# A change to a kernel

A Trainium2 kernel in raw Bass. Each change is traced through the code before it is run; then its result is given, and at the end why.

## The inputs

From the reference program:

~~~python
D_MODEL = 2048
BATCH = 1
SEQ = 2048
DEPTH = 1
CHUNK = 64
MEM_TOKENS = 256
MIX_WIDTH = D_MODEL
A_HEAD_DIM = 64
A_WIDTH = MIX_WIDTH // 2
A_HEADS = A_WIDTH // A_HEAD_DIM
A_KV_HEADS = max(1, A_HEADS // 8)
A_GROUP = A_HEADS // A_KV_HEADS
A_KV_WIDTH = A_KV_HEADS * A_HEAD_DIM
WINDOW = 128
WINDOW_CHUNKS = WINDOW // CHUNK
A_KEYS = WINDOW_CHUNKS * CHUNK
CONV_WIDTH = MIX_WIDTH // 4
CONV_TAPS = 3
MEM_HEADS = 4
MEM_WIDTH = MIX_WIDTH - A_WIDTH - CONV_WIDTH
MEM_HEAD_DIM = MEM_WIDTH // MEM_HEADS
N_BUCKETS = 32
MAX_DISTANCE = WINDOW
EPS = 1e-6
SPLIT_SIZES = (A_WIDTH, A_KV_WIDTH, A_KV_WIDTH, A_WIDTH,
               CONV_WIDTH, CONV_WIDTH, CONV_WIDTH, CONV_WIDTH,
               MEM_WIDTH, MEM_WIDTH)
IN_WIDTH = sum(SPLIT_SIZES)
kernel_name = "hymba_style_swa_sink_shortconv_memxattn_layer"
_drawn_inputs = setup_inputs
def setup_inputs(seed: int = 0) -> dict:
    key = jax.random.key(seed)
    ks = jax.random.split(key, 16)
    f32 = jnp.float32
    x = jax.random.normal(ks[0], (BATCH, SEQ, D_MODEL), f32)
    mem = jax.random.normal(ks[1], (BATCH, MEM_TOKENS, D_MODEL), f32)
    ln_gain = 1.0 + 0.02 * jax.random.normal(ks[2], (DEPTH, D_MODEL), f32)
    w_in = jax.random.normal(ks[3], (DEPTH, D_MODEL, IN_WIDTH), f32) * D_MODEL ** -0.5
    q_norm_a = 1.0 + 0.02 * jax.random.normal(ks[4], (DEPTH, A_HEAD_DIM), f32)
    k_norm_a = 1.0 + 0.02 * jax.random.normal(ks[5], (DEPTH, A_HEAD_DIM), f32)
    sinks = 0.5 * jax.random.normal(ks[6], (DEPTH, A_HEADS), f32)
    conv_w = jax.random.normal(ks[7], (DEPTH, CONV_TAPS, CONV_WIDTH), f32) * CONV_TAPS ** -0.5
    mem_ln_gain = 1.0 + 0.02 * jax.random.normal(ks[8], (DEPTH, D_MODEL), f32)
    w_mem_kv = jax.random.normal(ks[9], (DEPTH, D_MODEL, 2 * MEM_WIDTH), f32) * D_MODEL ** -0.5
    q_norm_m = 1.0 + 0.02 * jax.random.normal(ks[10], (DEPTH, MEM_HEAD_DIM), f32)
    k_norm_m = 1.0 + 0.02 * jax.random.normal(ks[11], (DEPTH, MEM_HEAD_DIM), f32)
    w_out = jax.random.normal(ks[12], (DEPTH, MIX_WIDTH, D_MODEL), f32) * MIX_WIDTH ** -0.5
    rel_bias = 0.5 * jax.random.normal(ks[13], (N_BUCKETS, A_HEADS), f32)
    return {"x": x, "mem": mem, "ln_gain": ln_gain, "w_in": w_in,
            "q_norm_a": q_norm_a, "k_norm_a": k_norm_a, "sinks": sinks, "conv_w": conv_w,
            "mem_ln_gain": mem_ln_gain, "w_mem_kv": w_mem_kv, "q_norm_m": q_norm_m,
            "k_norm_m": k_norm_m, "w_out": w_out, "rel_bias": rel_bias}
def setup_inputs(seed=0):
    import zlib
    import numpy as np
    out = dict(_drawn_inputs(seed))
    spreads = {}
    factors = {'ln_gain': 4.698,
     'q_norm_a': 57.51,
     'k_norm_a': 49.679,
     'sinks': 8.0,
     'mem_ln_gain': 41.3,
     'q_norm_m': 40.006,
     'k_norm_m': 40.375,
     'rel_bias': 8.0}
    for name, (base, spread) in spreads.items():
        noise = np.random.default_rng([zlib.crc32(name.encode()), seed]).standard_normal(out[name].shape)
        drawn = base * np.exp(spread * noise) if base else spread * noise
        out[name] = __import__('jax').numpy.asarray(drawn.astype(out[name].dtype))
    for name, factor in factors.items():
        out[name] = (out[name] * factor).astype(out[name].dtype)
    return out
~~~

## The kernel

This version passes the check below. Parts that the changes do not touch are left out, as marked.

~~~python
import itertools
import math
from contextlib import ExitStack
import numpy as np
import concourse.bass as bass
from concourse import mybir
F32 = mybir.dt.float32
F32R = mybir.dt.float32r
ALU = mybir.AluOpType
ACT = mybir.ActivationFunctionType
AX = mybir.AxisListType
P = 128
# ... lines 13 to 15 left out
A_HEAD, A_KV = 64, 2
# ... lines 17 to 22 left out
TOK = 512
GROUPS = SEQ // TOK
KT = D // P
TT = TOK // P
CHUNKS = TOK // CHUNK
SLOT = 1024
HALF = SLOT // 2
KV_SLOTS, SB_SLOTS = 4, 8
Q_A, KV_A, G_A, B_C, C_C, X_C, G_C, Q_M, G_M = 0, 1024, 1280, 2304, 2816, 3328, 3840, 4352, 4864
TOKEN_BLOCKS = ("KV", "QA0", "QA1", "QM")
BLOCKS = ["KV", "QA0", "QA1", "QM", "C", "X", "B"]
COLUMN = {"KV": KV_A, "QM": Q_M, "QA0": Q_A, "QA1": Q_A + 512, "C": C_C, "X": X_C, "B": B_C}
GROUP_SLOTS = KV_SLOTS + SB_SLOTS * (len(BLOCKS) - 1)
MEM_SLOTS = 2 * SB_SLOTS
OUT_BASE = MEM_SLOTS + GROUPS * GROUP_SLOTS
USES = len(BLOCKS)
MEM_USES = 2
MEM_DONE = 2
DONE = 3 * USES
# ... lines 42 to 72 left out
for _j, _b in enumerate(BLOCKS):
    _s += KV_SLOTS if _b == "KV" else SB_SLOTS
# ... lines 75 to 100 left out
PAIRS = 8
# ... lines 102 to 148 left out
def program(nc, x, mem, ln_gain, w_in, q_norm_a, k_norm_a, sinks, conv_w, mem_ln_gain, w_mem_kv,
# ... lines 150 to 154 left out
    with ctx:
        def sb(name, shape, dt=F32):
            return ctx.enter_context(nc.sbuf_tensor(name, shape, dt))
        def bank(name, shape):
            return ctx.enter_context(nc.psum_tensor(name, shape, F32))
        def sem(name):
            return ctx.enter_context(nc.semaphore(name))
        mix_at = -(-nc.sbuf_base // 32) * 32
        mix_hi = sb("mix_hi", [P, KT, TOK], F32R)
        mix_lo = sb("mix_lo", [P, KT, TOK], F32R)
        ungated = nc.alloc_sbuf_tensor_at("ungated", [P, KT, TOK], F32, offset=mix_at)
        early = nc.alloc_sbuf_tensor_at("early", [P, KT, TOK], F32, offset=mix_at + KT * TOK * 4)
        xt_at = -(-nc.sbuf_base // 32) * 32
        xt = sb("xt", [P, D])
        vals_at = -(-nc.sbuf_base // 32) * 32
        vals = sb("vals", [P, CHUNKS, A_KV, 2, A_HEAD], F32R)
        h_at = -(-nc.sbuf_base // 32) * 32
        h_hi = sb("h_hi", [P, KT, TOK], F32R)
        h_lo = sb("h_lo", [P, KT, TOK], F32R)
        x_low = nc.alloc_sbuf_tensor_at("x_low", [P, KT, TOK], F32, offset=h_at)
        half_top = nc.alloc_sbuf_tensor_at("half_top", [P, KT, TOK], F32,
# ... lines 176 to 183 stand in the diff
        keys = sb("keys", [P, A_KV, CHUNK + TOK])
        s_sum = nc.alloc_sbuf_tensor_at("s_sum", [P, 2, 512], F32, offset=keys_at)
        bias = sb("bias", [P, 8, KEYS])
        v_carry = sb("v_carry", [P, 2 * P])
        u3_at = -(-nc.sbuf_base // 32) * 32
        mem_k = sb("mem_k", [P, M_HEADS, MEM])
        mem_v_at = -(-nc.sbuf_base // 32) * 32
        mem_v = sb("mem_v", [P, 2, 512])
        p1 = xt[:, :].rearrange("p (t c) -> p t c", t=TT)
        u2 = nc.alloc_sbuf_tensor_at("u2", [P, TT, 512], F32, offset=vals_at)
        u3 = nc.alloc_sbuf_tensor_at("u3", [P, TT, 512], F32, offset=u3_at)
        ring_at = -(-nc.sbuf_base // 32) * 32
        probs = sb("probs", [P, 2, 512])
        squares = nc.alloc_sbuf_tensor_at("squares", [P, D], F32, offset=ring_at)
# ... lines 198 to 201 left out
        a_hi = nc.alloc_sbuf_tensor_at("a_hi", [P, 4, 512], F32R, offset=ring_at)
        a_lo = nc.alloc_sbuf_tensor_at("a_lo", [P, 4, 512], F32R, offset=ring_at + 4 * 512 * 4)
        a_hi_0 = nc.alloc_sbuf_tensor_at("a_hi_0", [P, 4, 512], F32R, offset=stage_at)
        a_lo_0 = nc.alloc_sbuf_tensor_at("a_lo_0", [P, 4, 512], F32R, offset=xt_at)
        ident = sb("ident", [P, P])
        minus_half = sb("minus_half", [P, 16])
        vec_rows = nc.alloc_sbuf_tensor_at("vec_rows", [VECS, P], F32, offset=mem_v_at)
# ... lines 209 to 235 left out
        acc = [bank(f"acc{b}", [P, 512]) for b in range(4)]
# ... lines 237 to 256 left out
        half_used = sem("half_used")
        dense_done = sem("dense_done")
        bank_free = [sem(f"bank_free{b}") for b in range(4)]
# ... lines 260 to 262 left out
        dve_low = sem("dve_low")
        first_in = [sem(f"first_in{i}") for i in range(TT)]
        x_squares = sem("x_squares")
        x_meaned = sem("x_meaned")
        x_scaled = sem("x_scaled")
        x_rstd = sem("x_rstd")
        x_turned = sem("x_turned")
        x_flipped = sem("x_flipped")
        x_hi = sem("x_hi")
        x_free = sem("x_free")
# ... lines 273 to 278 stand in the diff
        q_turned = sem("q_turned")
        q_out = [sem(f"q_out{kind}") for kind in range(3)]
        q_in = [sem(f"q_in{kind}") for kind in range(3)]
        k_squared = sem("k_squared")
        k_summed = sem("k_summed")
        k_meaned = sem("k_meaned")
        k_rstd = sem("k_rstd")
        k_normed = sem("k_normed")
        k_turned = sem("k_turned")
        k_ready = sem("k_ready")
# ... lines 289 to 334 left out
        OUT_DONE = GROUPS * 3 * USES + MEM_DONE
        def lows_of(count):
            return 2 * count - sum(1 for n in DVE_LOWS if n < count)
        def first_low_stands(eng, count):
            eng.wait_ge(lo_ready, lows_of(count) + 1)
        def second_low_stands(eng, count):
            if count in DVE_LOWS:
                eng.wait_ge(dve_low, DVE_LOWS.index(count) + 1)
            else:
                eng.wait_ge(lo_ready, lows_of(count) + 2)
        def product_stands(eng, r, i, t):
            n = r * len(PRODUCTS) + i
            if t < 3:
                eng.wait_ge(dense_done, OUT_DONE + 3 * n + t + 1)
            else:
                eng.wait_ge(half_used, 2 * (OUT_BASE + PRODUCT_SLOTS * (n + 1)))
        def product_banks(r, i):
            one, other = (ps_s, ps_t, ps_z, ps_o), acc
# ... lines 353 to 404 left out
        def out_block(r, token_half, column_half):
            row, col = (r // 4) * 1024 + 512 * token_half, (r % 2) * 1024 + 512 * column_half
            return slice(row, row + 512), slice(col, col + 512)
        def sums_stand(eng, done, b, slots):
            if b < 3:
                eng.wait_ge(dense_done, done + b + 1)
            else:
                eng.wait_ge(half_used, 2 * slots)
# ... lines 413 to 416 left out
        def q_blocks(kind):
            return slice(12, 16) if kind == 2 else slice(4 * kind, 4 * kind + 4)
# ... lines 419 to 422 left out
        def a_query(a, c, p):
            rows = slice(64 * (p // 2), 64 * (p // 2) + 64)
# ... lines 425 to 428 left out
        def h_fetch(eng, group, kq, to, landed):
            eng.dma_start(to.rearrange("p (x y) -> p x y", y=4 * 32),
# ... lines 431 to 452 left out
        def low_load(eng, kq):
            eng.wait_ge(half_used, 2 * OUT_BASE - 16 + 4 * kq + 4)
# ... lines 455 to 471 left out
        def _(sp):
# ... lines 473 to 505 left out
            for i, src in enumerate((q_norm_a, k_norm_a)):
                sp.dma_start(vec_rows[NORMS + i:NORMS + i + 1, :].rearrange("o (h d) -> o h d", h=2),
                             src.unsqueeze(1).broadcast_to([1, 2, A_HEAD])).then_inc(vecs_in, 16)
# ... lines 509 to 537 left out
            for g in range(GROUPS):
                base = g * GROUP_SLOTS + MEM_SLOTS
# ... lines 540 to 583 left out
        def _(pool):
# ... lines 585 to 591 left out
            def low(slot_mod, count):
                for half in range(1 if count in DVE_LOWS else 2):
                    at = 2 * (slot_mod % 2) + half
                    pool.wait_ge(hi_ready, 2 * count + half + 1)
                    nc.gpsimd.tensor_tensor(w_lo[:, at, :],
                                            raw[:, slot_mod, HALF * half:HALF * half + HALF],
                                            w_hi[:, at, :].bitcast(F32),
                                            ALU.subtract).then_inc(lo_ready, 1)
# ... lines 600 to 602 left out
            def query_root(g, kind, part):
                cols = slice(16 * part, 16 * part + 16)
                rsqrt(q_scale[:, cols], q_mean[:, cols], 16, q_meaned, g * 3 + kind + 1, q_rstd)
            def h_low(g, k):
                pool.wait_ge(x_hi, HIGH_QUADS + KT + g * KT + k + 1)
                nc.gpsimd.tensor_tensor(in_32s(h_lo[:, k, :]), x_row(h_buffer(k // 4), k),
                                        in_32s(h_hi[:, k, :].bitcast(F32)),
                                        ALU.subtract).then_inc(x_free, 1)
            def t_sum(g, n, first):
                done = 4 * (SB_SLOTS * g + n)
                b11, b12, b21, b22 = (stage[:, c, :] for c in range(4))
                if first == 0:
                    pool.wait_ge(t_in, 32 * (SB_SLOTS * g + n + 1))
                    nc.gpsimd.tensor_tensor(b11, b12, b11, ALU.subtract).then_inc(t_step, 1)
                    nc.gpsimd.tensor_tensor(b12, b22, b12, ALU.subtract).then_inc(t_step, 1)
                else:
                    pool.wait_ge(t_step, done + 2)
                    nc.gpsimd.tensor_tensor(b22, b22, b11, ALU.subtract).then_inc(t_step, 1)
                    pool.wait_ge(t_step, done + 3)
                    nc.gpsimd.tensor_tensor(b21, b21, b22, ALU.subtract).then_inc(t_step, 1)
# ... lines 623 to 635 left out
            for g in range(GROUPS):
                base = g * GROUP_SLOTS + MEM_SLOTS
# ... lines 638 to 655 left out
            def add_resid(r, to, t, made, loaded):
                pool.wait_ge(sums_read, reads_of(r) + made)
                pool.wait_ge(stage_in, 64 * nth_pair(r) + loaded)
                nc.gpsimd.tensor_tensor(to[:, t, :], to[:, t, :], stage[:, t, :],
                                        ALU.add).then_inc(resid_added, 1)
            def mix(r, block, first, end):
                quarter, rows = gated_rows(r, block)
                gates = {"c11": stage, "c22": u3, "c21": p1, "c12": u2}[block]
                if first == 0:
                    pool.wait_ge(half_in[quarter + 4 * (block[1] == "2")], 16 * (r // 4) + 16)
                for t in range(first, end):
                    pool.wait_ge(silu_ready, 16 * nth_pair(r) + MIXED_COUNT[block] + t + 1)
                    to = rows[:, 4 * quarter + t, :]
                    nc.gpsimd.tensor_tensor(to, gates[:, t, :], to, ALU.mult).then_inc(mixed, 1)
# ... lines 670 to 687 left out
        def _(act):
# ... lines 689 to 694 left out
            for b in (2, 3):
                act.sem_inc(bank_free[b], MEM_USES)
            def high(slot_mod, count, early_slot=False):
                act.wait_ge(raw_in[slot_mod], (count - slot_mod) * 4 + 16)
                for half in range(2):
                    if not early_slot:
                        act.wait_ge(half_used, 2 * (count - 2) + half + 1)
                    nc.scalar.activation(w_hi[:, 2 * (slot_mod % 2) + half, :],
                                         raw[:, slot_mod, HALF * half:HALF * half + HALF],
                                         ACT.Copy).then_inc(hi_ready, 1)
# ... lines 705 to 731 left out
            def x_scale_of(g, n):
                act.wait_ge(x_rstd, 2 + TT + g * TT + n + 1)
                act.wait_ge(x_squares, 2 + TT + g * TT + n + 1)
                nc.scalar.activation(x_bufs[n % 2], x_bufs[n % 2], ACT.Copy,
# ... lines 736 to 747 left out
            def half_load(r, n):
                if r < 2:
                    act.wait_ge(half_used, 2 * OUT_BASE)
# ... lines 751 to 757 left out
            def first_high(k):
                act.wait_ge(x_turned, 8 + k + 1)
                nc.scalar.activation(h_hi[:, k, :], turn_banks[k % 2][:, :], ACT.Copy,
                                     scale=gain[:, k:k + 1]).then_inc(x_hi, 1)
            def mem_high(quad):
                tile, q = quad % 2, quad // 2
                act.wait_ge(x_turned, quad + 1)
                for j in range(4):
                    k = 4 * q + j
                    hi = nc.scalar.activation(mix_hi[:, k, P * tile:P * tile + P],
                                              mem_banks[quad % 4][:, j * P:j * P + P],
                                              ACT.Copy, scale=mem_gain[:, k:k + 1])
                hi.then_inc(x_hi, 1)
            def h_high(g, k):
                act.wait_ge(h_in[k // 4], 16 * g + 16)
                act.wait_ge(half_used, 2 * (MEM_SLOTS + (g + 1) * GROUP_SLOTS - SB_SLOTS) + k + 1)
                nc.scalar.activation(in_32s(h_hi[:, k, :]), x_row(h_buffer(k // 4), k),
                                     ACT.Copy).then_inc(x_hi, 1)
            def rows_store(g, quarter):
                if quarter == 2:
                    for b in range(4):
                        act.wait_ge(bank_free[b], (g + 1) * USES + MEM_USES)
# ... lines 780 to 784 left out
            def t_load(g, n):
                act.wait_ge(k_turned, g + 3)
                act.wait_ge(t_stored, 16 * (SB_SLOTS * g + n))
                for half in range(2):
# ... lines 789 to 792 left out
                    act.dma_start(stage[:, :, :].rearrange("p (h n) c -> p h n c", h=2)[:, :, half, :],
                                  src[:, col:col + 512].rearrange(
                                      "(h k p) c -> k p h c", h=2, p=P)[n]).then_inc(t_in, 16)
            def t_store(g, n):
                act.wait_ge(t_step, 4 * (SB_SLOTS * g + n + 1))
                act.dma_start(w_sums[g, :, P * n:P * n + P, :].rearrange("s p c -> p s c"),
                              stage[:, :, :]).then_inc(t_stored, 16)
            def values_kv(g, slots):
                act.wait_ge(valued, g * UNITS + 1)
                act.wait_ge(t_stored, 16 * SB_SLOTS * g)
                act.wait_ge(k_turned, g + 2)
                nc.scalar.activation(vals[0:64, 0].rearrange("p a b c -> p (a b c)"),
# ... lines 805 to 815 stand in the diff
                    values_kv(g, slots)
                elif name in TOKEN_BLOCKS:
                    rows = early[:, q_blocks(j - 1), :]
                    if name == "QM":
                        act.wait_ge(h_stored, 16 * TT * (g + 1))
                    for t in range(4):
                        sums_stand(act, done, t, slots)
                        nc.scalar.activation(rows[:, t, :], acc[t][:, :],
                                             ACT.Copy).then_inc(bank_free[t], 1)
                elif name == "C":
                    act.wait_ge(x_flipped, (g + 1) * TT + 1)
                    for b in range(4):
                        sums_stand(act, done, b, slots)
                        nc.scalar.activation(ungated[:, 8 + b, :], acc[b][:, :],
                                             ACT.Copy).then_inc(bank_free[b], 1)
            def query_squares(j, name, g):
                if name in TOKEN_BLOCKS and name != "KV":
                    for t in range(4):
                        act.wait_ge(bank_free[t], g * USES + MEM_USES + j + 1)
# ... lines 835 to 837 left out
            def conv_latest_tap(g):
                for b in range(4):
                    act.wait_ge(bank_free[b], g * USES + MEM_USES + 6)
                    nc.scalar.activation(ungated[:, 8 + b, :], early[:, 8 + b, :], ACT.Copy,
# ... lines 842 to 860 left out
            def probs_high(g, u):
# ... lines 862 to 867 left out
                nc.scalar.activation(pt_hi[:, :], probs_t[:, u % 2, :, :].rearrange("p a q -> p (a q)"),
                                     ACT.Copy).then_inc(pt_high, 1)
            def attention_out(g, u):
# ... lines 871 to 873 left out
                if kind == "M":
                    to = ungated[:, 12 + 2 * c:14 + 2 * c, :].rearrange(
                        "p b (t i q) -> p b t i q", t=TT, i=4)[:, :, :, a, :]
                    nc.scalar.activation(to, ps_o[:, 0:256].rearrange("p (h t q) -> p h t q", h=2, t=TT),
                                         ACT.Copy).then_inc(o_ready, 1)
                else:
                    o = ps_o[:, :].rearrange("p (b h e q) -> p h b e q", b=4, h=2, e=2)
                    for h in range(2):
                        cp = nc.scalar.activation(
                            ungated[64 * h:64 * h + 64, 4 * a:4 * a + 4, CHUNK * c:CHUNK * c + CHUNK
                                    ].rearrange("p b (e q) -> p b e q", e=2),
                            o[64:128, h], ACT.Copy)
                    cp.then_inc(o_low, 1)
            act.wait_ge(vecs_turned, 1)
            nc.scalar.activation(vecs[:, 0:KT], ps_o[:, 0:KT], ACT.Copy).then_inc(vecs_ready, 1)
# ... lines 889 to 894 left out
            for s in range(MEM_SLOTS):
                if s == SB_SLOTS - 1:
                    act.wait_ge(x_rstd, 2)
                    for m in range(2):
                        act.wait_ge(half_used, 2 * SB_SLOTS) if m else act.wait_ge(dense_done, 1)
                        nc.scalar.activation(stage[:, 2 + m, :], acc[m][:, :], ACT.Copy,
                                             scale=mem_scale[:, m:m + 1]).then_inc(bank_free[m], 1)
                if s == MEM_SLOTS - 1:
                    for m in range(2):
                        act.wait_ge(half_used, 2 * MEM_SLOTS) if m else act.wait_ge(dense_done, 2)
                        nc.scalar.activation(mem_v[:, m, :], acc[m][:, :], ACT.Copy,
                                             scale=mem_scale[:, m:m + 1]).then_inc(bank_free[m], 1)
                high((s + 2) % 4, s + 2)
                if s == VECS_AT:
                    act.wait_ge(vecs_turned, 2)
                    nc.scalar.activation(vecs[:, KT:VECS], ps_z[:, KT:VECS],
                                         ACT.Copy).then_inc(vecs_ready, 1)
                if s in FIRST_SQUARE_AT:
                    first_square(FIRST_SQUARE_AT[s])
                if s == BIAS_AT:
                    act.wait_ge(bias_mm, 1)
                    nc.scalar.activation(bias_out_rows, ps_o[0:16, 0:REL],
                                         ACT.Copy).then_inc(bias_sb, 1)
# ... lines 918 to 921 left out
            def a_high(j, h):
# ... lines 923 to 940 left out
                if j >= 2:
                    act.wait_ge(half_used, 2 * (OUT_BASE + j - 2) + h + 1)
# ... lines 943 to 946 left out
                nc.scalar.activation(in_32s(a_parts(j, h)[0]), a_source(j, h),
                                     ACT.Copy).then_inc(a_hi_ready, 1)
            for g in range(GROUPS):
                base = g * GROUP_SLOTS + MEM_SLOTS
                last = g == GROUPS - 1
                for s in range(GROUP_SLOTS):
# ... lines 953 to 961 left out
                    if s in LAST_SLOT:
                        evacuate(*LAST_SLOT[s], g, base + s + 1)
                    if s == CONV_FIRST_AT:
                        conv_latest_tap(g)
                    high((s + 2) % 4, base + s + 2)
# ... lines 967 to 995 left out
            def gate_silu(r, block):
                gp = nth_pair(r)
                if block == "c11":
                    if r == 0:
                        act.wait_ge(half_used, 2 * (OUT_BASE + 2))
# ... lines 1001 to 1003 left out
                for t in range(TT):
# ... lines 1005 to 1008 left out
                    else:
                        i = {"c22": 4, "c21": 5, "c12": 6}[block]
                        act.wait_ge(sums_read, reads_of(r) + reads_in(r, i) - 4 + t + 1)
                        to = {"c22": u3, "c21": p1, "c12": u2}[block][:, t, :]
                        nc.scalar.activation(to, to, ACT.Silu).then_inc(silu_ready, 1)
            def rows_of(dram, r, token_half, column_half):
                rows, cols = out_block(r, token_half, column_half)
                return dram[rows, cols].rearrange("(t p) c -> p t c", p=P)
            for j in range(OUT_SLOTS):
# ... lines 1018 to 1024 left out
                if at == PRODUCT_SLOTS:
                    buffer_free(act, r, "c21")
                    for t in range(TT):
                        product_stands(act, r, 0, t)
                        nc.scalar.activation(p1[:, t, :], product_banks(r, 0)[t][:, :],
                                             ACT.Copy).then_inc(p1_kept, 1)
# ... lines 1031 to 1047 left out
                if at == 2:
                    act.wait_ge(mixed, 32 * (r // 4) + 20)
                    act.wait_ge(resid_added, 12 * n)
                    act.dma_start(stage[:, :, :], rows_of(x, r, 0, 1)).then_inc(stage_in, 16)
                if at == 11:
                    act.wait_ge(resid_added, 12 * n + 4)
                    act.dma_start(stage[:, :, :], rows_of(x, r, 0, 0)).then_inc(stage_in, 16)
                if at == 14:
                    act.wait_ge(sums_read, reads_of(r) + 8)
                    act.dma_start(rows_of(out, r, 0, 0), stage[:, :, :]).then_inc(stored["c11"], 16)
                if at == 16:
                    act.wait_ge(stored["c11"], 16 * n + 16)
                    act.dma_start(stage[:, :, :], rows_of(x, r, 1, 1)).then_inc(stage_in, 16)
                if at == 20:
                    act.wait_ge(resid_added, 12 * n + 8)
                    act.dma_start(stage[:, :, :], rows_of(x, r, 1, 0)).then_inc(stage_in, 16)
# ... lines 1064 to 1069 left out
            for t in range(TT):
                act.wait_ge(sums_read, reads_of(PAIRS) - TT + t + 1)
                rows, cols = out_block(PAIRS - 1, 0, 1)
                act.dma_start(out[rows, cols].rearrange("(t p) c -> t p c", p=P)[t], u2[:, t, :]
# ... lines 1074 to 1078 left out
        def _(dve):
# ... lines 1080 to 1085 left out
            def first_mean(tile):
# ... lines 1087 to 1089 left out
                nc.vector.tensor_scalar(x_mean[:, 1:2], x_sq[:, 0:1], 1.0 / D, EPS,
                                        ALU.mult, ALU.add).then_inc(x_meaned, 1)
# ... lines 1092 to 1096 left out
            def first_low(k):
                dve.wait_ge(x_hi, HIGH_QUADS + k + 1)
                nc.vector.scalar_tensor_tensor(
                    out=h_lo[:, k, :], in0=turn_banks[k % 2][:, :], scalar=gain[:, k:k + 1],
                    in1=h_hi[:, k, :].bitcast(F32), op0=ALU.mult,
                    op1=ALU.subtract).then_inc(x_free, 1)
            def mem_low(quad):
# ... lines 1104 to 1108 left out
                for j in range(4):
                    k = 4 * q + j
                    last = nc.vector.scalar_tensor_tensor(
# ... lines 1112 to 1114 left out
                        op0=ALU.mult, op1=ALU.subtract)
# ... lines 1116 to 1125 left out
            def weight_low(count):
                at = 2 * (count % 2) + 1
                dve.wait_ge(hi_ready, 2 * count + 2)
                nc.vector.tensor_tensor(w_lo[:, at, :], raw[:, count % 4, HALF:],
                                        w_hi[:, at, :].bitcast(F32), ALU.subtract).then_inc(dve_low, 1)
            def x_mean_of(g, n):
                dve.wait_ge(x_squares, 2 + TT + g * TT + n + 1)
                nc.vector.tensor_scalar(x_mean[:, 1:2], x_sq[:, 0:1], 1.0 / D, EPS,
                                        ALU.mult, ALU.add).then_inc(x_meaned, 1)
# ... lines 1135 to 1152 left out
            def key_means(rows, sq, width, count, raw_wait):
                raw_wait()
                nc.vector.tensor_tensor(sq, rows, rows, ALU.mult).then_inc(k_squared, 1)
                dve.wait_ge(k_squared, count)
                nc.vector.tensor_reduce(k_sq[:, :], sq.rearrange("p (h d) -> p h d", d=width), AX.X,
                                        ALU.add).then_inc(k_summed, 1)
                dve.wait_ge(k_summed, count)
                nc.vector.tensor_scalar(k_mean[:, :], k_sq[:, :], 1.0 / width, EPS,
                                        ALU.mult, ALU.add).then_inc(k_meaned, 1)
            def key_scale(rows, heads, width, count):
                dve.wait_ge(k_rstd, count)
                r = rows.rearrange("p (h d) -> p h d", d=width)
                nc.vector.tensor_tensor(r, r, k_scale[:, :].unsqueeze(2).broadcast_to([P, heads, width]),
                                        ALU.mult).then_inc(k_normed, 1)
            def keys_in(g):
# ... lines 1168 to 1170 left out
                dve.wait_ge(k_ready, g * 2 + 1)
                for a in range(A_KV):
                    for half in range(2):
                        last = nc.vector.tensor_scalar(
                            keys[64 * half:64 * half + 64, a, CHUNK:],
                            ps_t[64 * a:64 * a + 64, :], key_gain[64 * a:64 * a + 64, 0:1], None,
                            ALU.mult)
                last.then_inc(k_ready, 1)
            def values_low(g, slots):
# ... lines 1180 to 1192 stand in the diff
                dve.wait_ge(carried, g + 1)
                nc.vector.tensor_copy(v_carry[64:128, :], v[64:128, CHUNKS - 1, :]
                                      ).then_inc(v_ready, 1)
            def query_means(g, kind):
                n = QCOLS[kind]
                dve.wait_ge(q_squared, g * 3 + kind + 1)
                nc.vector.tensor_reduce(
                    q_sq[:, 0:n], ungated[:, q_blocks(kind), :].rearrange(
                        "p t (h d) -> p (t h) d", h=n // 4), AX.X, ALU.add).then_inc(q_summed, 1)
                dve.wait_ge(q_summed, g * 3 + kind + 1)
                nc.vector.tensor_scalar(q_mean[:, 0:n], q_sq[:, 0:n], n / 4 / 512, EPS,
                                        ALU.mult, ALU.add).then_inc(q_meaned, 1)
            def scale_queries(g, kind, part):
                n = QCOLS[kind]
                dve.wait_ge(q_rstd, g * 5 + Q_PARTS_DONE[kind] - Q_PARTS[kind] + part + 1)
                t = slice(TT // Q_PARTS[kind] * part, TT // Q_PARTS[kind] * (part + 1))
# ... lines 1209 to 1212 left out
            def turn_queries(g, kind, first, end):
                parts = Q_PARTS_DONE[kind] - Q_PARTS[kind] + (end - 1) // (TT // Q_PARTS[kind]) + 1
                dve.wait_ge(q_normed, g * 5 + parts)
                for t in range(first, end):
                    rows = early[:, q_blocks(kind), :][:, t, :].rearrange("p (h c j) -> p j h c", h=4, j=4)
                    if kind == 2:
                        to = flat(ungated, kind).rearrange("p (j h t a) -> p j h t a", j=4, h=4, t=TT)[
                            :, :, :, t, :]
                    else:
                        to = flat(ungated, kind).rearrange("p (j t h a) -> p j t h a", j=4, h=4, t=TT)[
                            :, :, t, :, :]
                    last = nc.vector.transpose(to, rows)
                if end == 4:
                    last.then_inc(q_turned, 1)
            def probs_low(g, u):
                dve.wait_ge(pt_high, g * LOCAL_UNITS + LOCAL[u] + 1)
                nc.vector.tensor_tensor(pt_lo[:, :],
                                        probs_t[:, u % 2, :, :].rearrange("p a q -> p (a q)"),
                                        pt_hi[:, :].bitcast(F32), ALU.subtract).then_inc(probs_t_ready, 1)
            def attention_sum(g, u):
# ... lines 1233 to 1235 left out
                for h in range(2):
                    o = ungated[64 * h:64 * h + 64, 4 * a:4 * a + 4, CHUNK * c:CHUNK * c + CHUNK
                                ].rearrange("p b (e q) -> p b e q", e=2)
                    last = nc.vector.tensor_tensor(o, hi[:, h], o, ALU.add)
# ... lines 1240 to 1247 left out
            def softmax(g, u):
# ... lines 1249 to 1260 left out
                else:
# ... lines 1262 to 1264 left out
                    for half in range(2):
                        last = nc.vector.tensor_tensor(
                            pb[:, 256 * half:256 * half + 256], pair_bank(2 * half)[:, 0:256],
                            bias[:, 4 * a + 2 * half:4 * a + 2 * half + 2, :].rearrange(
                                "p b k -> p (b k)"), ALU.add)
                    last.then_inc(biased, 1)
                    dve.wait_ge(biased, A + 1)
                    if c == 0:
                        dve.wait_ge(unmasked, min(g, 1) + 1)
                        prev = pb.rearrange("p (b k) -> p b k", b=4)[:, :, 0:CHUNK]
                        nc.vector.tensor_scalar(prev, prev, prev_mask[:, 0:1], None,
                                                ALU.add).then_inc(masked, 1)
# ... lines 1277 to 1283 left out
                    nc.vector.tensor_tensor(sink_in[:, :], sink_p[:, 4 * a:4 * a + 4], shift[:, :],
                                            ALU.add).then_inc(sink_ready, 1)
                    beside_exp(g, UNIT_SLOTS[u])
                    dve.wait_ge(exped, U + 2)
                    nc.vector.tensor_tensor(denom[:, :], total[:, :], sink_exp,
                                            ALU.add).then_inc(denom_ready, 1)
# ... lines 1290 to 1303 left out
            def conv_block(g, b):
# ... lines 1305 to 1310 left out
                link(nc.vector.scalar_tensor_tensor(
                    out=y[:, 1:], in0=u[:, 0:TOK - 1], scalar=taps[:, 1, b:b + 1], in1=y[:, 1:],
                    op0=ALU.mult, op1=ALU.add), 1)
                link(nc.vector.scalar_tensor_tensor(
                    out=y[:, 2:], in0=u[:, 0:TOK - 2], scalar=taps[:, 0, b:b + 1], in1=y[:, 2:],
                    op0=ALU.mult, op1=ALU.add), 2)
            def edge_products(g):
# ... lines 1318 to 1325 left out
                nc.vector.tensor_tensor(edge[:, :, 0], edge[:, :, 0], edge_of[:, :],
                                        ALU.add).then_inc(edge_step, 1)
            def conv_edges(g):
# ... lines 1329 to 1331 left out
                nc.vector.tensor_tensor(y, y, edge[:, :, :], ALU.add).then_inc(conv_step, 1)
                nc.vector.tensor_copy(carry[:, :, :], early[:, 8:12, TOK - 2:TOK]).then_inc(conv_step, 1)
                dve.wait_ge(conv_step, g * CONV_STEPS + 2)
            def evacuate(j, name, g, slots):
# ... lines 1336 to 1338 left out
                elif name == "X":
                    dve.wait_ge(h_stored, 16 * TT * (g + 1))
                    for b in range(4):
                        dve.wait_ge(bank_free[b], g * USES + MEM_USES + j)
                        sums_stand(dve, done, b, slots)
                        nc.vector.tensor_tensor(early[:, 8 + b, :], acc[b][:, :],
                                                ungated[:, 8 + b, :], ALU.mult
                                                ).then_inc(bank_free[b], 1)
                elif name == "B":
                    for b in range(4):
                        sums_stand(dve, done, b, slots)
                        y = ungated[:, 8 + b, :]
                        nc.vector.tensor_tensor(y, acc[b][:, :], y, ALU.mult).then_inc(bank_free[b], 1)
# ... lines 1352 to 1369 left out
            for i, width in enumerate((A_HEAD, M_HEAD)):
                nc.vector.scalar_tensor_tensor(
                    out=key_gain[:, i:i + 1], in0=norm_in[:, 2 * i:2 * i + 1],
                    scalar=width ** -0.5, in1=norm_in[:, 2 * i + 1:2 * i + 2],
                    op0=ALU.mult, op1=ALU.mult).then_inc(c_dve, 1)
            dve.wait_ge(c_dve, 5)
            def mem_raw():
                for m in range(2):
                    dve.wait_ge(bank_free[m], 1)
# ... lines 1379 to 1381 left out
            mem_keys = stage[:, 2:4, :].rearrange("p m c -> p (m c)")
            key_means(mem_keys, xt[:, 0:1024], M_HEAD, 1, mem_raw)
# ... lines 1384 to 1403 left out
            def a_sum(j, h):
# ... lines 1405 to 1407 left out
                if name == "S3":
                    ins = (a_tile(r, "low", HALF_K + k), s2, ALU.subtract)
                elif name == "S1":
                    ins = (a_tile(r, "top", k), s2, ALU.add)
                elif name == "S4":
# ... lines 1413 to 1416 left out
                    ins = (a_tile(r, "top", HALF_K + k), s2, ALU.subtract)
# ... lines 1418 to 1422 left out
            def a_low(j, h):
                dve.wait_ge(a_hi_ready, 2 * j + h + 1)
                hi, lo = a_parts(j, h)
                nc.vector.tensor_tensor(in_32s(lo), a_source(j, h), in_32s(hi.bitcast(F32)),
                                        ALU.subtract).then_inc(a_lo_ready, 1)
            def s2_tiles(r, n):
# ... lines 1429 to 1435 left out
                for k in (k0, k0 + 1):
                    low = a_tile(r, "low", k)
                    nc.vector.tensor_tensor(low, low, a_tile(r, "top", k),
                                            ALU.subtract).then_inc(s2_step, 1)
                for k in (k0, k0 + 1):
                    low = a_tile(r, "low", k)
                    dve.wait_ge(s2_step, 16 * (r // 2) + 4 * n + (k - k0) + 1)
                    nc.vector.tensor_tensor(low, low, a_tile(r, "low", HALF_K + k),
                                            ALU.add).then_inc(s2_step, 1)
            def last_mix(r, block, first, end):
# ... lines 1446 to 1450 left out
                for t in range(first, end):
                    dve.wait_ge(silu_ready, 16 * nth_pair(r) + MIXED_COUNT[block] + t + 1)
                    to = rows[:, 4 * quarter + t, :]
                    nc.vector.tensor_tensor(to, gates[:, t, :], to, ALU.mult).then_inc(mixed, 1)
            def combine(r, i):
                out_to, addend = {1: (u2, p1), 2: (stage, stage), 3: (u3, p1), 4: (u3, u3), 5: (p1, p1),
# ... lines 1457 to 1471 left out
                for t in range(TT):
                    product_stands(dve, r, i, t)
                    nc.vector.tensor_tensor(out_to[:, t, :], product_banks(r, i)[t][:, :],
                                            addend[:, t, :], ALU.add).then_inc(sums_read, 1)
            for g in range(GROUPS):
                base = g * GROUP_SLOTS + MEM_SLOTS
                last = g == GROUPS - 1
                for s in range(GROUP_SLOTS):
                    if last and s >= GROUP_SLOTS - 2:
                        for h in range(2):
                            a_low(s - GROUP_SLOTS + 2, h)
                    if s in LAST_SLOT:
# ... lines 1484 to 1491 stand in the diff
                    if s == EDGES_AT:
                        edge_products(g)
                    if s in VALUES_AT and UNIT[VALUES_AT[s]][0] == "A":
                        attention_sum(g, VALUES_AT[s])
                    if s in SPLIT_AT and s not in SCORES_AT:
                        probs_low(g, SPLIT_AT[s])
                    if s in SCORES_AT:
                        softmax(g, SCORES_AT[s])
                        turn_probs(g, SCORES_AT[s])
# ... lines 1501 to 1537 left out
        def _(pe):
# ... lines 1539 to 1548 left out
            def in_order(inner, banks, bank_major):
                if bank_major:
                    return [(h, kk, b) for b in range(banks) for h in range(2) for kk in range(inner)]
                return [(h, kk, b) for h in range(2) for b in range(banks) for kk in range(inner)]
            def feature_slot(s, par, count, uses):
                edge_slot = s == 0 or s == SB_SLOTS - 1
                first_low_stands(pe, count)
                if edge_slot:
                    second_low_stands(pe, count)
                for h, kk, b in in_order(1, 4, edge_slot):
                    if s == 0 and h == 0:
                        pe.wait_ge(bank_free[b], uses)
                    if not edge_slot and h == 1 and b == 0:
                        second_low_stands(pe, count)
                    k, c = 2 * s + h, P * b
                    last = split_product(
                        acc[b][:, :], (w_hi[:, 2 * par + h, c:c + P], w_lo[:, 2 * par + h, c:c + P]),
                        (h_hi[:, k, :], h_lo[:, k, :]), k == 0, k == KT - 1)
                    if s == SB_SLOTS - 1 and h == 1 and b < 3:
                        last.then_inc(dense_done, 1)
                    if b == 3:
                        last.then_inc(half_used, 1)
            def token_slot(s, slots, par, count, uses, hi, lo, tiles):
                per = KT // slots
                inner = per // 2
                width = SLOT // per
                edge_slot = s == 0 or s == slots - 1
                first_low_stands(pe, count)
                if edge_slot:
                    second_low_stands(pe, count)
                for h, kk, t in in_order(inner, tiles, edge_slot):
                    if s == 0 and uses is not None and h == kk == 0:
                        pe.wait_ge(bank_free[t], uses)
                    if not edge_slot and h == 1 and t == kk == 0:
                        second_low_stands(pe, count)
                    k, c = per * s + inner * h + kk, width * kk
                    last = split_product(
                        acc[t][:, 0:width], (hi[:, k, P * t:P * t + P], lo[:, k, P * t:P * t + P]),
                        (w_hi[:, 2 * par + h, c:c + width], w_lo[:, 2 * par + h, c:c + width]),
                        s == h == kk == 0, s == slots - 1 and h == 1 and kk == inner - 1)
# ... lines 1589 to 1594 stand in the diff
                banks, par = product_banks(r, i), j % 2
                first_low_stands(pe, OUT_BASE + j)
                pe.wait_ge(a_lo_ready, 2 * j + 1)
                for h in range(2):
                    if h == 1:
                        second_low_stands(pe, OUT_BASE + j)
                        pe.wait_ge(a_lo_ready, 2 * j + 2)
                    for t in range(TT):
                        if s == h == 0:
                            before_product(r, i, t)
                        cols = slice(P * t, P * t + P)
                        at = 2 * par + h
                        first = s == h == 0 and i in OPENS
                        hi, lo = a_parts(j, h)
                        if gating(r):
                            st, mv = (w_hi[:, at, cols], w_lo[:, at, cols]), (hi, lo)
                        else:
                            st, mv = (hi[:, cols], lo[:, cols]), (w_hi[:, at, :], w_lo[:, at, :])
                        nc.tensor.matmul(banks[t][:, :], st[0], mv[0],
                                         start=first, stop=False, skip_group_check=True)
                        nc.tensor.matmul(banks[t][:, :], st[0], mv[1],
                                         start=False, stop=False, skip_group_check=True)
                        last = nc.tensor.matmul(banks[t][:, :], st[1], mv[0],
                                                start=False, stop=s == 3 and h == 1,
                                                skip_group_check=True)
                        if s == 3 and h == 1 and t < 3:
                            last.then_inc(dense_done, 1)
                        if t == 3:
                            last.then_inc(half_used, 1)
            def before_product(r, i, t):
# ... lines 1625 to 1638 left out
                else:
                    pe.wait_ge(bank_free[t], GROUPS * USES + MEM_USES)
# ... lines 1641 to 1656 left out
            def scores(g, u):
# ... lines 1658 to 1676 left out
                else:
# ... lines 1678 to 1681 left out
                    for p in PAIR_ORDER:
                        rows = slice(64 * (p // 2), 64 * (p // 2) + 64)
# ... lines 1684 to 1688 left out
            def values(g, u):
# ... lines 1690 to 1705 left out
                else:
                    if LOCAL[u] == 0:
                        pe.wait_ge(v_ready, g + 1)
                    v = vals[:, c, a].rearrange("p b c -> p (b c)")
# ... lines 1710 to 1712 left out
            def turn_keys(g):
# ... lines 1714 to 1717 left out
                for t in range(TT):
                    last = nc.tensor.transpose(ps_t[:, P * t:P * t + P],
                                               stage[:, 2, P * t:P * t + P], ident[:, :])
# ... lines 1721 to 1723 left out
            for s in range(MEM_SLOTS):
                if s < SB_SLOTS and s % 2 == 0:
                    pe.wait_ge(x_free, s + 2)
                token_slot(s % 8, SB_SLOTS, s % 2, s, 1 if s == 8 else None, mix_hi, mix_lo, 2)
# ... lines 1728 to 1741 left out
                if s == K_TURN_MEM:
                    pe.wait_ge(k_normed, 1)
                    pe.wait_ge(bias_sb, 1)
                    for half in range(2):
                        for h in range(M_HEADS):
                            last = nc.tensor.transpose(
                                (ps_o if half == 0 else ps_z)[:, P * h:P * h + P],
                                stage[:, 2 + half, P * h:P * h + P], ident[:, :])
                        last.then_inc(k_turned, 1)
            for g in range(GROUPS):
                base = g * GROUP_SLOTS + MEM_SLOTS
                at = 0
                for j, name in enumerate(BLOCKS):
                    uses = g * USES + MEM_USES + j
                    for s in range(KV_SLOTS if name == "KV" else SB_SLOTS):
# ... lines 1757 to 1763 stand in the diff
                            feature_slot(s, at % 2, base + at, uses)
                        if at in VALUES_AT:
                            values(g, VALUES_AT[at])
                        if at in SCORES_AT:
                            scores(g, SCORES_AT[at])
                        if at == K_TURN_SLOT:
                            turn_keys(g)
                        at += 1
            for j in range(OUT_SLOTS):
# ... lines 1773 to 1775 left out
def kernel(**inputs):
# ... lines 1777 to 1780 left out
    for name in _INS:
        a = np.ascontiguousarray(inputs[name])
        if name == "sinks":
            a = a[0].reshape(A_KV, 4, 2).transpose(1, 0, 2)
            a = np.ascontiguousarray(np.repeat(np.repeat(a.reshape(4, 4), 2, axis=1), 32, axis=0))
        if name == "rel_bias":
            a = np.ascontiguousarray(a.reshape(BUCKETS, A_KV, 4, 2).transpose(0, 2, 1, 3).reshape(
# ... lines 1788 to 1805 left out
~~~

## The check

Each version is built for the chip and then run in the instruction-level simulator with its race detector on. The run must end, and the outputs must be finite and agree with the reference within bounds. A version can fail by a data race, a semaphore race, a deadlock, NaN or inf, wrong values, a read of memory that it has not written, or a refusal by the build. The simulator fills memory that was never written with NaN and refuses most reads of bytes that still belong to an earlier tile.

## Change 1, to the kernel above

~~~diff
--- before.py
+++ after.py
@@ -176,8 +176,10 @@
                                            offset=h_at + KT * TOK * 4)
         x_top, half_low = early, ungated
         raw = sb("raw", [P, 4, SLOT])
-        w_hi = sb("w_hi", [P, 4, HALF], F32R)
-        w_lo = sb("w_lo", [P, 4, HALF], F32R)
+        w_at = -(-nc.sbuf_base // 32) * 32
+        w_both = sb("w_both", [P, 2, 4, HALF], F32R)
+        w_hi = nc.alloc_sbuf_tensor_at("w_hi", [P, 4, HALF], F32R, offset=w_at)
+        w_lo = nc.alloc_sbuf_tensor_at("w_lo", [P, 4, HALF], F32R, offset=w_at + 4 * HALF * 4)
         stage_at = -(-nc.sbuf_base // 32) * 32
         stage = sb("stage", [P, TT, 512])
         keys_at = -(-nc.sbuf_base // 32) * 32
@@ -273,6 +275,8 @@
         carried = sem("carried")
         v_hi = sem("v_hi")
         v_ready = sem("v_ready")
+        v_low = sem("v_low")
+        kv_copied = sem("kv_copied")
         pt_high = sem("pt_high")
         o_low = sem("o_low")
         q_normed = sem("q_normed")
@@ -805,11 +809,15 @@
                                      v_carry[64:128, :], ACT.Copy).then_inc(carried, 1)
                 for t in range(TT):
                     sums_stand(act, g * DONE + MEM_DONE, t, slots)
-                    nc.scalar.activation(vals[:, 2 * t + 1, :, 0, :],
-                                         acc[t][:, 128:256].rearrange("p (a c) -> p a c", a=A_KV),
-                                         ACT.Copy)
-                    nc.scalar.activation(stage[:, 2, t * P:t * P + P], acc[t][:, 0:128],
-                                         ACT.Copy).then_inc(v_hi, 1)
+                    nc.scalar.activation(stage[:, 2:4, t * P:t * P + P],
+                                         acc[t][:, 256:512].rearrange("p (a c) -> p a c", a=2),
+                                         ACT.Copy).then_inc(kv_copied, 1)
+                for t in range(TT):
+                    act.wait_ge(bank_free[t], g * USES + MEM_USES + 1)
+                nc.scalar.activation(
+                    vals[:, :, :, :, :].rearrange("p (t w) a b c -> p w t a b c", w=2)[:, 1, :, :, 0, :],
+                    stage[:, 3, :].rearrange("p (t a c) -> p t a c", t=TT, a=A_KV),
+                    ACT.Copy).then_inc(v_hi, 1)
             def evacuate(j, name, g, slots):
                 done = g * DONE + MEM_DONE + 3 * j
                 if name == "KV":
@@ -1180,13 +1188,17 @@
                 v = vals[:, :, :, :, :].rearrange("p w a b c -> p w (a b c)").bitcast(F32)
                 w = vals[:, :, :, :, :].rearrange("p w a b c -> p w (a b c)")
                 for t in range(TT):
-                    dve.wait_ge(v_hi, g * 4 + t + 1)
-                    nc.vector.tensor_tensor(vals[:, 2 * t + 1, :, 1, :],
-                                            acc[t][:, 128:256].rearrange("p (a c) -> p a c", a=A_KV),
-                                            vals[:, 2 * t + 1, :, 0, :].bitcast(F32),
-                                            ALU.subtract).then_inc(bank_free[t], 1)
+                    dve.wait_ge(kv_copied, TT * g + t + 1)
+                    to = stage[:, 2:4, t * P:t * P + P]
+                    nc.vector.tensor_tensor(to, acc[t][:, 0:256].rearrange("p (a c) -> p a c", a=2), to,
+                                            ALU.add).then_inc(bank_free[t], 1)
+                dve.wait_ge(v_hi, g + 1)
+                odd = vals[:, :, :, :, :].rearrange("p (t w) a b c -> p w t a b c", w=2)[:, 1]
+                nc.vector.tensor_tensor(odd[:, :, :, 1, :],
+                                        stage[:, 3, :].rearrange("p (t a c) -> p t a c", t=TT, a=A_KV),
+                                        odd[:, :, :, 0, :].bitcast(F32), ALU.subtract).then_inc(v_low, 1)
+                dve.wait_ge(v_low, g + 1)
                 for t in range(TT):
-                    dve.wait_ge(bank_free[t], g * USES + MEM_USES + 1)
                     last = nc.vector.tensor_copy(w[64:128, 2 * t, :], v[0:64, 2 * t + 1, :])
                     if t < TT - 1:
                         nc.vector.tensor_copy(w[0:64, 2 * t + 2, :], v[64:128, 2 * t + 1, :])
@@ -1484,8 +1496,9 @@
                         evacuate(*LAST_SLOT[s], g, base + s + 1)
                     if s == KV_SLOTS:
                         def kv_raw():
-                            dve.wait_ge(v_hi, g * 4 + 4)
-                        key_means(stage[:, 2, :], stage[:, 3, :], A_HEAD, g + 2, kv_raw)
+                            for t in range(TT):
+                                dve.wait_ge(bank_free[t], g * USES + MEM_USES + 1)
+                        key_means(stage[:, 2, :], stage[:, 1, :], A_HEAD, g + 2, kv_raw)
                         key_scale(stage[:, 2, :], 8, A_HEAD, g + 2)
                     if s == K_TURN_SLOT:
                         keys_in(g)
@@ -1589,6 +1602,29 @@
                     if s == slots - 1 and h == 1 and kk == inner - 1 and t < tiles - 1:
                         last.then_inc(dense_done, 1)
                     if t == tiles - 1 and kk == inner - 1:
+                        last.then_inc(half_used, 1)
+            def key_value_slot(s, par, count, uses):
+                width = SLOT // 4
+                edge_slot = s == 0 or s == KV_SLOTS - 1
+                first_low_stands(pe, count)
+                if edge_slot:
+                    second_low_stands(pe, count)
+                for h, kk, t in in_order(2, TT, edge_slot):
+                    if s == 0 and h == kk == 0:
+                        pe.wait_ge(bank_free[t], uses)
+                    if not edge_slot and h == 1 and t == kk == 0:
+                        second_low_stands(pe, count)
+                    k, cols = 4 * s + 2 * h + kk, slice(width * kk, width * kk + width)
+                    tokens = slice(P * t, P * t + P)
+                    final = s == KV_SLOTS - 1 and h == kk == 1
+                    nc.tensor.matmul(acc[t][:, :], h_hi[:, k, tokens], w_both[:, :, 2 * par + h, cols],
+                                     start=k == 0, stop=final, skip_group_check=True)
+                    last = nc.tensor.matmul(acc[t][:, 0:width], h_lo[:, k, tokens],
+                                            w_hi[:, 2 * par + h, cols], start=False, stop=final,
+                                            skip_group_check=True)
+                    if final and t < TT - 1:
+                        last.then_inc(dense_done, 1)
+                    if t == TT - 1 and kk == 1:
                         last.then_inc(half_used, 1)
             def product_slot(j):
                 r, i, s = j // PAIR_SLOTS, j % PAIR_SLOTS // PRODUCT_SLOTS, j % PRODUCT_SLOTS
@@ -1757,7 +1793,7 @@
                         if at < KV_SLOTS:
                             pe.wait_ge(x_free, 8 + g * KT + 4 * at + 4)
                         if name == "KV":
-                            token_slot(s, KV_SLOTS, at % 2, base + at, uses, h_hi, h_lo, TT)
+                            key_value_slot(s, at % 2, base + at, uses)
                         elif name in TOKEN_BLOCKS:
                             token_slot(s, SB_SLOTS, at % 2, base + at, uses, h_hi, h_lo, TT)
                         else:
~~~

### Trace

1. The diff, in order.
 - Allocation: `w_both` [P, 2, 4, 512] F32R; `w_hi` and `w_lo` become tensors placed at `w_at` and `w_at + 8192`.
 - Semaphores: `v_low` and `kv_copied` are added.
 - ACT `values_kv`: copies `acc[t][:, 256:512]` to `stage[:, 2:4]`, waits `bank_free`, writes the high parts of the odd `vals`, and increments `v_hi` once per group.
 - DVE `values_low`: adds `acc[t][:, 0:256]` into stage, increments `bank_free`, makes the low values and waits `v_low`.
 - `kv_raw`: waits `bank_free`; squares move from `stage[:, 3]` to `stage[:, 1]`.
 - PE: `key_value_slot` replaces `token_slot` for KV.

2. Layout. HALF is 512, so one plane of `w_both` is 4*512*4 = 8192 bytes per partition. `w_both[:, 0]` is `w_hi` and `w_both[:, 1]` starts at `w_at + 4 * HALF * 4`, which is `w_lo`. The total stays 16384 bytes, so nothing grows. Nobody writes under the name `w_both`; its bytes are written through `w_hi` (ACT) and `w_lo` (Pool, DVE), all as F32R. PE waits `first_low_stands` and `second_low_stands`, and each low subtraction waits `hi_ready`, so both planes stand before the read. The bytes have writers. No printed line shows a builder check by name.

3. PE operands. For s = 0, h = 0, kk = 0: k = 0, cols 0:256, moving `w_both[:, :, 2*par, 0:256]` is [P, 2, 256], 512 columns into the 512-column bank, exactly 2 KiB. `start` is true only there, clearing the bank's bits and overwriting all 512 columns. The second matmul adds `h_lo * w_hi` to columns 0:256, whose bits are now set. The Trainium skill's PSUM page says a matmul without `first_mm` adds where the bit is set. For s = 1, h = 1, kk = 0: k = 6. For s = 3, h = kk = 1: k = 15, the last of 16. Columns 0:256 hold hi·hi + lo·hi and columns 256:512 hold hi·lo. Their sum is the three-term product.

4. PE counts. `dense_done` rises once for each t < 3 at the final matmul: 3 per block, as before. `half_used` rises at t = 3, kk = 1, for h = 0 and 1: 2 per slot, 8 over four slots. Does the increment free a half too soon? In slots 0 and 3 the order is bank major, so t = 3, h = 0, kk = 1 is the last reader of half 0. In slots 1 and 2, h is outermost and t = 3, kk = 1 is again last. The second half's wait precedes (h, t, kk) = (1, 0, 0). No early release is found.

5. ACT first pass, g = 0. It waits `k_turned` >= 2, both memory key turns, so `stage[:, 2:4]` is free. `sums_stand(act, 2, t, slots)` orders each bank after PE. The copy puts the K correction in row 2 and the V correction in row 3, columns 128t onward. For g = 1 it waits `t_stored` >= 128 and `k_turned` >= 3, covering the previous T stores and key turn. The last group, by the same formula, waits for `16 * SB_SLOTS * g`.

6. Bank sharing. DVE waits `kv_copied` >= 4g + t + 1 before reading `acc[t][:, 0:256]`. ACT's read of the same bank is complete by then, so no collision arises. DVE then increments `bank_free[t]`, which therefore covers both readers before QA0's first matmul waits for it. The add takes one PSUM input, legal on VectorE, and each element is read and written in place.

7. Can ACT's `bank_free` wait be met by other increments? Memory use brings each semaphore to 2; KV brings it to 7g + 3, exactly `g * USES + MEM_USES + 1`. The next increment is ACT's QA0 evacuation, later on ACT and behind PE, which itself waits for 7g + 3. Only the KV increment can complete this value. `kv_raw` uses the same value, and by then DVE has itself issued those increments.

8. Mutual waiting. ACT copies all four tiles without needing DVE, then waits for four adds. DVE makes those adds on `kv_copied` alone, then waits `v_hi`, which follows ACT's odd-value copy. There is no cycle inside the pair. Both loops call `evacuate` near the top of their slot; PE's KV slots need highs issued at earlier slots. Some work beside it is left out and is not guessed at.

9. Value indices. Viewing `vals` as (t w) with w = 2 and taking w = 1 gives chunks 1, 3, 5, 7, the old `2 * t + 1`. Output [P, 4, 2, 64] has element strides 512, 128, 1; `stage[:, 3]` as (t a c) has 128, 64, 1. V was columns 128:256 before and is row 3 now. The low write selects b = 1 and subtracts b = 0. Three free dimensions fit the three-pattern layout named by the Trainium skill's page on DVE scalar operands, if its 3-D counts free dimensions; the SBUF page keeps the channel count separate from the step/count pairs.

10. Same-engine reads. The DRAIN does not protect read after write. DVE's adds to `stage[:, 3]` pass through `bank_free`, ACT and `v_hi` before DVE reads. The low values are waited for by `v_low` before the `tensor_copy` chain. The removed per-tile wait was that same protection, now replaced. ACT's high values are covered by `v_hi` >= g + 1. `key_means` waits for all four adds before reading row 2.

11. Does `stage[:, 1]` belong to someone at key time? For g >= 1 its previous user is the T store, waited by ACT before `kv_copied`, hence before DVE's square. The next user is `t_load`, which waits `k_turned` >= g + 3; this follows `k_normed`, after the reduce consumed the squares through `k_meaned` and `k_rstd`. The same chain follows DVE's `v_hi` and `v_low` waits, so row 3 is also finished with. For g = 0 the setup users of row 1 stand in omitted lines.

12. Weighing. The arithmetic, bank lifetimes and counts close. The riskiest new access is DVE's read of `acc[t][:, 0:256]` beside ACT's read of the same bank, closed by `dve.wait_ge(kv_copied, TT * g + t + 1)`. What remains open is an unseen setup use of `stage[:, 1]` and the builder's handling of `w_both`. The forecast is a pass.

Verdict before the run: it passes the check (chance of passing: 77 in 100).

### Result

The version read memory that it had not written, or went out of bounds.

~~~text
RuntimeError: Attempt to read data for sbuf tensor w_both (id: 17) accessed memory that's potentially conflicting with
  - w_hi_53 (line 181, 
~~~

## Trying a fix

The printed message names a read of `w_both` as conflicting with `w_hi_53`, line 181; it is cut after that. Change 1 allocates `w_both` and then lays two further tensors, `w_hi` and `w_lo`, over its planes. ACT's `high` writes through `w_hi`; Pool's `low` and DVE's `weight_low` write through `w_lo`. `key_value_slot` reads `w_both[:, :, 2 * par + h, cols]`, a name under which nothing was written. The semaphores order those writes, but their bytes stand under other tensors, so step 2's claim that the bytes have writers is not enough. The repair must give writers and readers one tensor. Slicing both planes from `w_both` does so for every access at one place and keeps the wide matmul. No other printed new read has this slip: `stage` and `vals` are written under their own names.

~~~diff
--- before.py
+++ after.py
@@ -177,8 +177,7 @@
         x_top, half_low = early, ungated
         raw = sb("raw", [P, 4, SLOT])
-        w_at = -(-nc.sbuf_base // 32) * 32
         w_both = sb("w_both", [P, 2, 4, HALF], F32R)
-        w_hi = nc.alloc_sbuf_tensor_at("w_hi", [P, 4, HALF], F32R, offset=w_at)
-        w_lo = nc.alloc_sbuf_tensor_at("w_lo", [P, 4, HALF], F32R, offset=w_at + 4 * HALF * 4)
+        w_hi = w_both[:, 0, :, :]
+        w_lo = w_both[:, 1, :, :]
         stage_at = -(-nc.sbuf_base // 32) * 32
         stage = sb("stage", [P, TT, 512])
~~~

Both planes now belong to `w_both`, so its wide read finds bytes written under the same tensor. Shapes stay [P, 4, HALF], the space stays 16384 bytes, and every printed use only slices. The risks are a left-out use that needs a tensor instead of a slice, a strided read judged together with the slots between its planes, and a fault in the new ACT and DVE handshake that the first stop hid. A pass is more likely. Chance of passing: 76 in 100.

The patched version passed the check.

The pass confirms that one tensor for writers and readers is what the simulator wanted, and the check found no second fault behind the first stop. The addresses, instructions and waits stay as they were in the failing version, so the patch quiets the check while the program does the same; it was not run on a chip. It gives up no overlap and no part of the change.

## Why change 1 failed

The rule comes from the stated check and the message: the simulator treats bytes as belonging to the tensor that wrote them, and refuses most reads through another tensor at the same address. Before the change `token_slot` read `w_hi` and `w_lo` under the names they were written by. By the Trainium skill's SBUF page an operand is a start address with step and count pairs, so a name does not reach the chip.

The trace in hindsight. Step 2 went wrong. It recorded "Nobody writes under the name `w_both`", then wrote "The bytes have writers." It took matching addresses and semaphore waits as enough, and let the absence of a printed builder check stand as clearance, although the stated check has the simulator refuse bytes that still belong to an earlier tile. The allocation lines, `high`'s destination and the moving operand of `key_value_slot` together showed the mismatch before the run.

Step 12 then ranked DVE's read of `acc[t][:, 0:256]` as the riskiest new access and left `w_both` as an open doubt behind a pass. The patched version keeps that read and its wait, and passes. The counts of steps 3, 4, 5, 7 and 9 hold on recounting: 8 `half_used` increments per KV block, `bank_free` at 7g + 3, and element strides 512, 128, 1.

To carry over. When a change adds a second tensor over the same SBUF bytes, check that every read goes through the tensor that wrote the bytes; under this simulator, for most reads, an equal address and a correct wait do not suffice, while views sliced from one tensor, with the same waits, do.
